# A change to a kernel

A Trainium2 kernel in raw Bass. Each change is traced through the code before it is run; then its result is given, and at the end why.

## The inputs

From the reference program:

~~~python
D_MODEL = 1024
BATCH = 1
SEQ = 512
DEPTH = 2
EPS = 1e-6
HEAD_DIM = 64
Q_BLOCK = 128
LRU_WIDTH = 512
LRU_BLOCKS = 8
LRU_BLOCK = LRU_WIDTH // LRU_BLOCKS
CONV_WIDTH = 4
LRU_C = 8.0
NSA_HEADS = 8
NSA_KV_GROUPS = 2
NSA_HPG = NSA_HEADS // NSA_KV_GROUPS
CMP_LEN = 32
CMP_STRIDE = 16
CMP_HIDDEN = 128
SLC_LEN = 64
SLC_TOPN = 8
WIN = 512
FORCE_SCORE = 1e4
DSA_HEADS = 16
DSA_KV_HEADS = 2
DSA_HPG = DSA_HEADS // DSA_KV_HEADS
IDX_HEADS = 8
IDX_DIM = 64
IDX_TOPK_MAX = 256
D_FF = -(-8 * D_MODEL // (3 * 256)) * 256
NSA_Q = NSA_HEADS * HEAD_DIM
NSA_KV = NSA_KV_GROUPS * HEAD_DIM
IN0_SIZES = (LRU_WIDTH, LRU_WIDTH, NSA_Q, NSA_KV, NSA_KV, NSA_KV, NSA_KV, NSA_KV, NSA_KV, NSA_HEADS * 3)
IN0 = sum(IN0_SIZES)
MIX0 = LRU_WIDTH + NSA_Q
IN1_SIZES = (DSA_HEADS * HEAD_DIM, DSA_KV_HEADS * HEAD_DIM, DSA_KV_HEADS * HEAD_DIM, IDX_HEADS * IDX_DIM, IDX_DIM, IDX_HEADS)
IN1 = sum(IN1_SIZES)
MIX1 = DSA_HEADS * HEAD_DIM
A_WIDTH = D_MODEL // 2
CHUNK = 128
BLOCK = 128
def setup_inputs(seed=0):
    out = dict(first_inputs(seed))
    for name, value in second_inputs(seed + 1).items():
        if name != "x":
            out[name + "_2"] = value
    return out
def setup_inputs(seed=0):
    import zlib
    import numpy as np
    out = dict(_drawn_inputs(seed))
    spreads = {}
    factors = {'l0_norm_mix': 3.32,
     'l0_norm_ffn': 2.95,
     'l0_mod_b': 2.993,
     'l0_conv_b': 4.936,
     'l0_lru_ba': 8.0,
     'l0_lru_bx': 8.0,
     'l0_cmp_pe_k': 7.447,
     'l0_cmp_w1_k': 2.783,
     'l0_cmp_w2_k': 2.684,
     'l1_norm_mix': 3.877,
     'l1_norm_ffn': 2.92,
     'l1_mod_b': 4.042,
     'even_norm_g_2': 3.423,
     'even_b_in_2': 3.221,
     'even_v_ln_g_2': 8.0,
     'even_v_ln_b_2': 8.0,
     'even_b_s_2': 6.364,
     'even_conv_b_2': 3.26,
     'even_conv_ln_g_2': 16.002,
     'even_conv_ln_b_2': 16.433,
     'odd_norm_g_2': 8.0,
     'ffn_norm_g_2': 3.054,
     'ffn_conv_b_2': 3.133,
     'final_norm_g_2': 8.092}
    for name, (base, spread) in spreads.items():
        noise = np.random.default_rng([zlib.crc32(name.encode()), seed]).standard_normal(out[name].shape)
        drawn = base * np.exp(spread * noise) if base else spread * noise
        out[name] = jnp.asarray(drawn.astype(out[name].dtype))
    for name, factor in factors.items():
        out[name] = (out[name] * factor).astype(out[name].dtype)
    return out
~~~

## The kernel

This version passes the check below. Parts that the changes do not touch are left out, as marked.

~~~python
from contextlib import ExitStack
import numpy as np
import concourse.bass as bass
from concourse import mybir
F32 = mybir.dt.float32
F32R = mybir.dt.float32r
ALU = mybir.AluOpType
ACT = mybir.ActivationFunctionType
AX_X = mybir.AxisListType.X
P = 128
D = 1024
T = 512
KB = D // P
QB = T // P
HD = 64
SCALE = HD ** -0.5
EPS = 1e-6
NEG = -1e30
TAKEN = -3e38
FF = 2816
FC = FF // P
PARTS = (8, 8, 6)
LRU = 512
LC = LRU // P
CMP_LEN, CMP_STRIDE, NCMP = 32, 16, (T - 32) // 16 + 1
TOPK = 128
IDX_HEADS = 8
TAPS_LRU, TAPS_CONV, TAPS_FFN = 4, 31, 3
RING = 4
LRU_C = 8.0
IDX_SCALE = HD ** -0.5
LOWEST = -3e38
MRING = 2
FFN_PANELS = 2 * FC + KB * len(PARTS)
P_AX = 0
P_AGATE = P_AX + LC
P_Q0 = P_AGATE + LC
P_KC, P_VC, P_KS, P_KW, P_VS, P_VW = range(P_Q0 + 4, P_Q0 + 10)
P_OUT0 = P_VW + 1
P_FFN0 = P_OUT0 + KB
P_QI = P_FFN0 + FFN_PANELS
P_KI = P_QI + 4
P_V1 = P_KI + 1
P_Q1 = P_V1 + 1
P_K1 = P_Q1 + KB
P_OUT1 = P_K1 + 1
P_FFN1 = P_OUT1 + KB
P_AG = P_FFN1 + FFN_PANELS
P_U = P_AG + 8
# ... lines 50 to 55 left out
P_OUT3 = P_V3 + KB
P_FFN3 = P_OUT3 + KB
N_PANELS = P_FFN3 + FFN_PANELS
MOD = 6 * KB
MOD_FIRST = 2 * KB
MOD_TWICE = 6
MOD_UNTIL = MOD_TWICE + (2 * MOD - MOD_FIRST - 2 * MOD_TWICE)
def mods_beside(p):
    if p < MOD_TWICE:
        return [MOD_FIRST + 2 * p, MOD_FIRST + 2 * p + 1]
    return [MOD_FIRST + MOD_TWICE + p] if p < MOD_UNTIL else []
COLS = {}
# ... lines 68 to 77 left out
N_COLS = _at
def build(nc, A):
    with ExitStack() as ctx:
        base = (nc.sbuf_base + 63) // 64 * 64
        place = [base]
        def sb(name, shape, dt=F32, at=None):
            size = int(np.prod(shape[1:])) * 4
            where = place[0] if at is None else at
            if at is None:
                place[0] += (size + 63) // 64 * 64
            return nc.alloc_sbuf_tensor_at(name, list(shape), dt, offset=where)
        def sem(name):
            return ctx.enter_context(nc.semaphore(name))
        bank = [ctx.enter_context(nc.psum_tensor(f"bank{n}", [P, 512], F32)) for n in range(8)]
        MODBANK = bank[7]
        x = sb("x", [P, KB, T])
        h_hi = sb("h_hi", [P, KB, T], F32R)
        h_lo = sb("h_lo", [P, KB, T], F32R)
        raw = sb("raw", [P, RING, KB * P])
        w_hi = sb("w_hi", [P, RING, KB * P], F32R)
        w_lo = sb("w_lo", [P, RING, KB * P], F32R)
        modraw = sb("modraw", [P, MRING, KB * P])
        cols = sb("cols", [P, N_COLS])
        ident = sb("ident", [P, P])
        ones = sb("ones", [P, P])
        swap = sb("swap", [P, P])
        modv = sb("modv", [P, 2 * MOD])
        gains = sb("gains", [P, 4 * KB])
        plain = sb("plain", [P, 2])
        csil = sb("csil", [P, KB])
        root = sb("root", [P, 2 * QB])
        mask = sb("mask", [P, QB, T])
        cmask = sb("cmask", [P, QB, 32])
        stat = sb("stat", [P, 3, 64])
        w_small = sb("w_small", [P, KB, 24])
        small = sb("small", [P, QB, 24])
        gx = place[0]
        g_hi = sb("g_hi", [P, KB, T], F32R)
        g_lo = sb("g_lo", [P, KB, T], F32R)
        vx = place[0]
        place[0] += 24 * 1024
        sx = place[0]
        place[0] += 24 * 1024
        assert place[0] <= nc.sbuf_usable_end
        def g(name, shape, kib, dt=F32):
            return sb(name, shape, dt, at=gx + int(kib * 1024))
        def v(name, shape, kib):
            return sb(name, shape, at=vx + int(kib * 1024))
        def s(name, shape, kib):
            return sb(name, shape, at=sx + int(kib * 1024))
# ... lines 128 to 142 left out
        ya = g("ya", [P, LC, T], 8.25)
        q0 = g("q0", [P, 4, T], 16.25)
        kcT = g("kcT", [P, T], 24.25)
        vcT = g("vcT", [P, T], 26.25)
        ksT = g("ksT", [P, T], 28.25)
        w1 = v("w1", [P, CMP_LEN, P], 0)
        kwT = v("kwT", [P, T], 16)
        w2 = v("w2", [P, 2, HD], 18)
        peT = v("peT", [HD, 2, CMP_LEN], 18.5)
        cbias = v("cbias", [P, 2], 18.75)
        hid = v("hid", [P, 2, 32], 18.8125)
        kcmp = v("kcmp", [P, 32], 19.0625)
        vcmp = v("vcmp", [32, P], 19.1875)
        vtok0 = v("vtok0", [P, QB, 256], 20)
        lruw = s("lruw", [P, 2, LC, P], 0)
        xc = s("xc", [P, LC, T], 4)
        inp = s("inp", [P, LC, T], 12)
        rt = axp
        rr = s("rr", [P, T], 20)
        ee = s("ee", [P, T], 22)
        sp = sb("sp", [P, 6, LC])
        cprob = s("cprob", [P, 2, 8, 32], 8)
        cst = s("cst", [P, 2, 4, 8], 10)
        cpT = s("cpT", [32, 8, P], 12)
        q1 = g("q1", [P, KB, T], 0)
        qi = g("qi", [P, 4, T], 16)
        kiT = g("kiT", [P, T], 24)
        k1T = g("k1T", [P, T], 26)
        v1t = g("v1t", [P, QB, P], 28)
        iacc = v("iacc", [P, QB - 1, T], 0)
        irel = v("irel", [P, 2, T], 6)
        top8 = v("top8", [P, 3, 8], 10)
        pad = g("pad", [P, 4, TAPS_CONV - 1 + T], 0)
        cout = g("cout", [P, 4, T], 8.5)
        u2 = g("u2", [P, 4, T], 16.5)
        v2t = v("v2t", [P, QB, 512], 0)
        wsT = v("wsT", [P, 8, P], 8)
        rows = v("rows", [P, 3, 512], 12)
        bs = v("bs", [P, 4, P], 18)
        lnst = v("lnst", [P, QB, 16], 20)
        sg = s("sg", [P, 2, T], 12)
        ysp = s("ysp", [P, 2, T], 16)
        q3 = g("q3", [P, KB, T], 0)
        k3 = g("k3", [P, KB, T], 16)
        v3t = v("v3t", [P, QB, D], 0)
        rope = v("rope", [P, 2, T], 16)
        rot = s("rot", [P, 2, T], 0)
        rot2 = s("rot2", [P, T], 4)
        raw_landed = [sem(f"raw_landed{n}") for n in range(RING)]
        mod_landed = [sem(f"mod_landed{n}") for n in range(MRING)]
        consts_landed = sem("consts_landed")
        x_landed = sem("x_landed")
        lru_landed = sem("lru_landed")
        w1_landed = sem("w1_landed")
        masks_landed = sem("masks_landed")
        layer2_landed = sem("layer2_landed")
        rope_landed = sem("rope_landed")
        small_landed = sem("small_landed")
        filled = sem("filled")
        hi_ready = sem("hi_ready")
        lo_ready = sem("lo_ready")
        panel_done = sem("panel_done")
        bank_free = sem("bank_free")
        mod_used = sem("mod_used")
        csil_ready = sem("csil_ready")
# ... lines 208 to 214 left out
        t_ready = sem("t_ready")
        h_hi_ready = sem("h_hi_ready")
        h_lo_ready = sem("h_lo_ready")
        x_norm = sem("x_norm")
        yout_ready = sem("yout_ready")
        yout_stored = sem("yout_stored")
        silu_ready = sem("silu_ready")
        cgate_ready = sem("cgate_ready")
        prod_ready = sem("prod_ready")
        f_hi_ready = sem("f_hi_ready")
        f_lo_ready = sem("f_lo_ready")
        score_ready = sem("score_ready")
        masked_ready = sem("masked_ready")
        exp_ready = sem("exp_ready")
        pt_done = sem("pt_done")
        pt_copied = sem("pt_copied")
        pv_done = sem("pv_done")
        o_done = sem("o_done")
        ot_done = sem("ot_done")
        ot_hi = sem("ot_hi")
        ot_lo = sem("ot_lo")
        spexp = sem("spexp")
        conv_ready = sem("conv_ready")
        lgate_done = sem("lgate_done")
        lsig_ready = sem("lsig_ready")
# ... lines 240 to 249 left out
        cmp_done = sem("cmp_done")
# ... lines 251 to 281 left out
        def col(name, n=0):
            at = COLS[name] + n
            return cols[:, at:at + 1]
        one, zero = plain[:, 0:1], plain[:, 1:2]
        H_OF = {0: 0, 1: 1, 2: 2, 3: 3, 5: 4, 7: 5, 8: 6, 9: 7}
        SQ_AT = [KB * r if r <= 6 else KB * r - 4 for r in range(12)]
        def gain(r, k):
            if r < 4:
                return gains[:, r * KB + k:r * KB + k + 1]
            return col({4: "final1", 5: "even", 7: "ffn2", 8: "odd", 9: "ffn3", 10: "final2"}[r], k)
        def shift(r, k):
            if r < 4:
                at = (r // 2) * MOD + (0 if r % 2 == 0 else 3 * KB) + k
                return modv[:, at:at + 1]
            return zero
        def out_gate(layer, ffn, n):
            if layer < 2:
                at = layer * MOD + (5 if ffn else 2) * KB + n
                return modv[:, at:at + 1]
            return one
        TURNS = ((QB - 1, 0), (QB - 2, 1))
        UNITS0 = [(i, c, b, br) for both in TURNS for br in (1, 2) for c in range(4) for b in range(2) for i in both]
        UNITS1 = [(i, c, b, 0) for both in TURNS for c in range(KB) for b in range(2) for i in both]
        U_AT = [0, len(UNITS0), len(UNITS0) + len(UNITS1)]
        def q_of(run, unit):
            i, c, b, _ = unit
            src = (q0, q1, q3)[run]
            return src[HD * b:HD * b + HD, c, P * i:P * i + P]
        def k_of(run, unit):
            i, c, b, br = unit
            rows_, n = slice(HD * b, HD * b + HD), P * (i + 1)
            if run == 0:
                return (ksT if br == 1 else kwT)[rows_, 0:n]
            return k1T[rows_, 0:n] if run == 1 else k3[rows_, c, 0:n]
        def head_of(run, unit):
            _, c, b, _ = unit
            return (c + 4 * b, c + KB * b, 2 * c + b)[run]
        def v_of(run, unit, j):
            _, c, b, br = unit
            if run == 0:
                return vtok0[:, j, P * (br - 1) + HD * b:P * (br - 1) + HD * b + HD]
            if run == 1:
                return v1t[:, j, HD * b:HD * b + HD]
            at = HD * head_of(run, unit)
            return v3t[:, j, at:at + HD]
        def o_of(run, unit):
            i, at = unit[0], HD * head_of(run, unit)
            return (orow if run == 0 else orow2)[:, i, at:at + HD]
        def block_out(run, i, f):
            return (orow if run == 0 else orow2)[:, i, P * f:P * f + P]
        ROUNDS = 2
        OT_WIDE = [2, 4, 4]
        OT_AT = [0, ROUNDS * QB, 2 * ROUNDS * QB]
        FIRST_OUT = [4, 0, 0]
        def turned(run):
            return MODBANK[:, 512 - P * OT_WIDE[run]:512]
        def rounds_at(n):
            out, half = [], len(UNITS1) // 2
            for turn_, both in enumerate(TURNS):
                for m, (i, r) in enumerate([(i, r) for i in both for r in range(ROUNDS)]):
                    when = half + 4 + 3 * m if turn_ == 0 else len(UNITS1)
                    if when == n:
                        out.append((2 * ROUNDS * turn_ + m, i, r))
            return out
        def done_for(m):
            return len(UNITS1) // 2 if m < 2 * ROUNDS else len(UNITS1)
        SBANK = (0, 1, 6)
        @block.sync
        def _(sp_):
            def load_raw(p, slot=None, after=None):
                if after is not None:
                    sp_.wait_ge(lo_ready, after)
                sp_.dma_start(raw[:, p % RING if slot is None else slot, :], A["panels"][p])\
                    .then_inc(raw_landed[p % RING if slot is None else slot], 16)
            def load_mod(q, slot, after=None):
                if after is not None:
                    sp_.wait_ge(mod_used, after)
                sp_.dma_start(modraw[:, slot, :], A["mods"][q]).then_inc(mod_landed[slot], 16)
            sp_.dma_start(cols[:, :], A["cols"]).then_inc(consts_landed, 16)
            for q in range(MOD_FIRST):
                load_mod(q, q % MRING, q - 1 if q >= MRING else None)
                if q >= MOD_FIRST - RING:
                    load_raw(q - (MOD_FIRST - RING))
            for p in range(MOD_TWICE):
                load_raw(p + RING, after=p + 1)
                for q in mods_beside(p):
                    load_mod(q, q % MRING, q - 1)
            q_first, n = mods_beside(MOD_TWICE)[0], (MOD_UNTIL - MOD_TWICE) // 4
            with sp_.Fori(0, n) as it:
                for j in range(4):
                    p = MOD_TWICE + j
                    load_raw(it * 4 + (p + RING), (p + RING) % RING, it * 4 + (p + 1))
                    load_mod(it * 4 + (q_first + j), (q_first + j) % MRING, it * 4 + (q_first + j - 1))
            p_first = MOD_UNTIL + RING
            n = (N_PANELS - p_first) // 4
            with sp_.Fori(0, n) as it:
                for j in range(4):
                    load_raw(it * 4 + (p_first + j), (p_first + j) % RING, it * 4 + (p_first + j - RING + 1))
            for p in range(p_first + 4 * n, N_PANELS):
                load_raw(p, after=p - RING + 1)
        @block.gpsimd
        def _(pool):
            def split_lo(p, slot):
                pool.wait_ge(hi_ready, p + 1)
                pool.tensor_tensor(w_lo[:, slot, :], raw[:, slot, :], w_hi[:, slot, :].bitcast(F32), ALU.subtract)\
                    .then_inc(lo_ready, 1)
            def split_from(p0, n):
                with pool.Fori(0, n // RING) as it:
                    for j in range(RING):
                        split_lo(it * RING + (p0 + j), (p0 + j) % RING)
                for p in range(p0 + n // RING * RING, p0 + n):
                    split_lo(p, p % RING)
            split_from(0, P_AG)
            pool.wait_ge(layer2_landed, 48)
            pool.affine_select(out=wsT[:, :, :], in_=wsT[:, :, :], compare_op=ALU.is_ge, fill=0.0, base=0,
                               pattern=[[0, 8], [1, P]], channel_multiplier=-1).then_inc(ws_masked, 1)
            split_from(P_AG, N_PANELS - P_AG)
        @block.tensor
        def _(pe):
            def three(out, w_h, w_l, m_h, m_l, start, stop):
                pe.matmul(out, w_h, m_h, start=start, stop=False)
                pe.matmul(out, w_h, m_l, start=False, stop=False)
                return pe.matmul(out, w_l, m_h, start=False, stop=stop)
            def mod_panel(q, slot, landed, out):
                pe.wait_ge(mod_landed[slot], landed)
                for k in range(KB):
                    m = pe.matmul(out, modraw[:, slot, P * k:P * k + P], csil[:, k:k + 1],
                                  start=(k == 0), stop=(k == KB - 1))
                m.then_inc(mod_used, 1)
            def mod_column(q):
                return MODBANK[:, 0:2 * MOD].rearrange("p (n o) -> p n o", o=1)[:, q, :]
            def panel(p, slot, m_hi, m_lo, nk=KB, moving=None, tokens=False):
                pe.wait_ge(lo_ready, p + 1)
                if not isinstance(p, int) or p >= RING:
                    pe.wait_ge(bank_free, p - RING + 1)
                if tokens:
                    if moving is not None:
# ... lines 419 to 431 left out
            def panels(p0, n, m_hi, m_lo, nk=KB, moving=None, tokens=False, mods=False):
                with pe.Fori(0, n // 4) as it:
                    for j in range(4):
                        panel(it * 4 + (p0 + j), (p0 + j) % RING, m_hi, m_lo, nk, moving if j == 0 else None, tokens)
                        if mods:
                            q = mods_beside(p0)[0] + j
                            mod_panel(None, q % MRING, it * 32 + 16 * (q // MRING + 1), mod_column(it * 4 + q))
                for p in range(p0 + n // 4 * 4, p0 + n):
                    panel(p, p % RING, m_hi, m_lo, nk, None, tokens)
            def with_mods(p):
                for q in mods_beside(p):
                    mod_panel(q, q % MRING, 16 * (q // MRING + 1), mod_column(q))
            def rstd(r):
                pe.wait_ge(acc_ready, r + 1)
                for j in range(QB):
                    m = pe.matmul(bank[4][:, j:j + 1], acc[:, P * j:P * j + P], ones[:, 0:1], start=True, stop=True)
                m.then_inc(sums_ready, 1)
                pe.wait_ge(diag_ready, r + 1)
                for j in range(QB):
                    m = pe.matmul(bank[5][:, P * j:P * j + P], ones[:, :], diag[:, j, :], start=True, stop=True)
                m.then_inc(rstd_ready, 1)
            def ffn(layer, p0, r):
                f, p = FC * layer, p0
                for n, size in enumerate(PARTS):
                    panels(p, 2 * size, h_hi, h_lo, moving=(h_lo_ready, KB * H_OF[r]) if n == 0 else None,
                           mods=p < MOD_UNTIL)
                    p += 2 * size
                    panels(p, KB, g_hi, g_lo, size, moving=(f_lo_ready, f), mods=p < MOD_UNTIL)
                    p += KB
                    f += size
            def attention(run):
                units, at = (UNITS0, UNITS1, UNITS1)[run], U_AT[run]
                def scores(n):
                    if n >= 3:
                        pe.wait_ge(masked_ready, at + n - 2)
                    w = P * (units[n][0] + 1)
                    pe.matmul(bank[SBANK[n % 3]][:, 0:w], q_of(run, units[n]), k_of(run, units[n]), start=True, stop=True)\
                        .then_inc(score_ready, 1)
                def turn(n):
                    pe.wait_ge(exp_ready, at + n + 1)
                    if n >= 2:
                        pe.wait_ge(pt_copied, at + n - 1)
                    for j in range(units[n][0] + 1):
                        m = pe.transpose(bank[2 + n % 2][:, P * j:P * j + P], prob[:, n % 3, P * j:P * j + P], ident[:, :])
                    m.then_inc(pt_done, 1)
                def values(n):
                    pe.wait_ge(pt_copied, at + n + 1)
                    if n >= 2:
                        pe.wait_ge(o_done, at + n - 1)
                    last = units[n][0]
                    for j in range(last + 1):
                        m = pe.matmul(bank[4 + n % 2][:, 0:HD], probT[:, n % 2, P * j:P * j + P], v_of(run, units[n], j),
                                      start=(j == 0), stop=(j == last))
                    m.then_inc(pv_done, 1)
                def turn_out(m, i, r):
                    pe.wait_ge(o_done, at + done_for(m))
                    if OT_AT[run] + m:
                        pe.wait_ge(ot_lo, OT_AT[run] + m)
                    wide = OT_WIDE[run]
                    for f in range(wide):
                        tr = pe.transpose(turned(run)[:, P * f:P * f + P], block_out(run, i, wide * r + f), ident[:, :])
                    tr.then_inc(ot_done, 1)
                for n in range(3):
                    scores(n)
                for n in range(len(units)):
                    turn(n)
                    if n + 3 < len(units):
                        scores(n + 3)
                    if n:
                        values(n - 1)
                    for m, i, r in rounds_at(n):
                        turn_out(m, i, r)
                values(len(units) - 1)
                for m, i, r in rounds_at(len(units)):
                    turn_out(m, i, r)
            def small_products(n):
                pe.wait_ge(small_landed, 16)
                for j in range(QB):
                    for k in range(KB):
                        for part in (h_hi, h_lo):
                            m = pe.matmul(bank[6][:, 32 * j:32 * j + n], part[:, k, P * j:P * j + P].bitcast(F32),
                                          w_small[:, k, 0:n], start=(k == 0 and part is h_hi),
                                          stop=(k == KB - 1 and part is h_lo))
                m.then_inc(gate_done, 1)
# ... lines 516 to 520 left out
            def lru_gates(c):
                pe.wait_ge(conv_ready, c + 1)
                pe.wait_ge(lru_landed, 16)
                if c:
                    pe.wait_ge(lsig_ready, 2 * c)
                for w in range(2):
                    m = pe.matmul(bank[4 + w][:, :], lruw[:, w, c, :], xc[:, c, :], start=True, stop=True)
                m.then_inc(lgate_done, 1)
            def hidden(kv, src):
                pe.wait_ge(w1_landed, 16 * (3 + kv))
                if kv:
# ... lines 532 to 543 left out
                for gr in range(2):
# ... lines 545 to 547 left out
                    else:
                        m = pe.matmul(bank[5][0:NCMP, HD * gr:HD * gr + HD], hid[:, gr, 0:NCMP], w2[:, 1, :],
                                      start=True, stop=True)
                m.then_inc(cmp_done, 1)
            for p in range(P_VS):
                panel(p, p % RING, h_hi, h_lo, moving=(h_lo_ready, 0) if p == 0 else None)
# ... lines 554 to 559 left out
            small_products(24)
            pe.wait_ge(bank_free, P_OUT0)
            pe.wait_ge(lsig_ready, 2 * LC)
            hidden(0, kcT)
            hidden(1, vcT)
            pe.wait_ge(cmp_ready, 2)
            for i in range(QB):
                if i:
                    pe.wait_ge(cmax_ready, i)
                for c in range(4):
                    for b in range(2):
                        rows_ = slice(HD * b, HD * b + HD)
                        m = pe.matmul(bank[b][:, 32 * c:32 * c + NCMP], q0[rows_, c, P * i:P * i + P], kcmp[rows_, 0:NCMP],
                                      start=True, stop=True)
                m.then_inc(cs_done, 1)
                pe.wait_ge(cexp_ready, i + 1)
                for hh in range(8):
                    m = pe.transpose(bank[2 + hh // 4][0:NCMP, P * (hh % 4):P * (hh % 4) + P],
                                     cprob[:, i % 2, hh, 0:NCMP], ident[:, :])
                m.then_inc(cpt_done, 1)
                pe.wait_ge(cpt_copied, 2 * i + 2)
                if i:
                    pe.wait_ge(co_done, i)
                for hh in range(8):
                    m = pe.matmul(bank[4][:, HD * hh:HD * hh + HD], cpT[0:NCMP, hh, :],
                                  vcmp[0:NCMP, HD * (hh % 2):HD * (hh % 2) + HD], start=True, stop=True)
                m.then_inc(cpv_done, 1)
            pe.wait_ge(co_done, QB)
            attention(0)
            for p in range(P_OUT0, P_OUT0 + KB):
                if p == P_OUT0:
                    pe.wait_ge(y_lo, LC)
                    pe.wait_ge(ot_lo, OT_AT[1])
                panel(p, p % RING, h_hi, h_lo)
                with_mods(p)
            rstd(1)
            ffn(0, P_FFN0, 1)
            rstd(2)
            for p in range(P_QI, P_V1):
                panel(p, p % RING, h_hi, h_lo, moving=(h_lo_ready, KB * H_OF[2]) if p == P_QI else None)
            panel(P_V1, P_V1 % RING, h_hi, h_lo, tokens=True)
            pe.wait_ge(small_landed, 32)
            small_products(8)
            pe.wait_ge(bank_free, P_V1)
            n = 0
            for i in range(1, QB):
                for hh in range(IDX_HEADS):
# ... lines 607 to 609 left out
                    pe.matmul(bank[4 + n % 2][:, 0:P * (i + 1)], qi[rows_, hh // 2, P * i:P * i + P],
                              kiT[rows_, 0:P * (i + 1)], start=True, stop=True).then_inc(idx_done, 1)
                    n += 1
            panels(P_Q1, KB + 1, h_hi, h_lo)
            pe.wait_ge(bank_free, P_OUT1)
            attention(1)
            pe.wait_ge(ot_lo, OT_AT[2])
# ... lines 617 to 643 left out
            def swapped(n):
                pe.wait_ge(rot_copied, n + 1)
                if n >= 2:
                    pe.wait_ge(rot_done, n - 1)
                pe.matmul(bank[4 + n % 2][:, :], swap[:, :], rot[:, n % 2, :], start=True, stop=True).then_inc(swap_done, 1)
# ... lines 649 to 654 left out
            for p in range(P_V3 + 1, P_OUT3):
                panel(p, p % RING, h_hi, h_lo, tokens=True)
            pe.wait_ge(bank_free, P_OUT3)
            pe.wait_ge(rot_done, 2 * KB)
            attention(2)
# ... lines 660 to 665 left out
        def _(act):
            def split_hi(p, slot=None, landed=None):
                if isinstance(p, int):
                    if p >= N_PANELS:
                        return
                    slot, landed = p % RING, 16 * (p // RING + 1)
                act.wait_ge(raw_landed[slot], landed)
                if not isinstance(p, int) or p >= RING:
                    act.wait_ge(panel_done, p - RING + 1)
                act.activation(w_hi[:, slot, :], raw[:, slot, :], ACT.Copy).then_inc(hi_ready, 1)
            def split_hi_loop(it, p):
                split_hi(it * 4 + p, p % RING, it * 16 + 16 * (p // RING + 1))
            def square(r, n, src):
                if n >= 2:
                    act.wait_ge(squares_added, SQ_AT[r] + n - 1)
                act.activation(sq[:, n % 2, :], src, ACT.Square).then_inc(squares_ready, 1)
            def take_root(r, width=D):
                act.wait_ge(sums_ready, r + 1)
                act.activation(root[:, 0:QB], bank[4][:, 0:QB], ACT.Sqrt, bias=EPS, scale=1.0 / width)\
                    .then_inc(root_ready, 1)
            def h_high(r):
                for k in range(KB):
                    act.wait_ge(t_ready, KB * H_OF[r] + k + 1)
                    act.activation(h_hi[:, k, :], tn[:, k % 2, :], ACT.Identity, bias=shift(r, k)).then_inc(h_hi_ready, 1)
            def project(p0, r):
                for n in range(KB):
                    split_hi(p0 + n + RING)
                    act.wait_ge(bank_free, p0 + n + 1)
                    square(r, n, x[:, n, :])
            def ffn(layer, p0, r):
# ... lines 696 to 720 left out
            def attention(run):
                units, at = (UNITS0, UNITS1, UNITS1)[run], U_AT[run]
                def copy_turned(n):
                    act.wait_ge(pt_done, at + n + 1)
                    if n >= 2:
                        act.wait_ge(pv_done, at + n - 1)
                    w = P * (units[n][0] + 1)
                    act.activation(probT[:, n % 2, 0:w], bank[2 + n % 2][:, 0:w], ACT.Copy).then_inc(pt_copied, 1)
                def out_high(m, i, r):
                    wide = OT_WIDE[run]
                    f = FIRST_OUT[run] + wide * r
                    act.wait_ge(ot_done, OT_AT[run] + m + 1)
                    act.activation(h_hi[:, f:f + wide, P * i:P * i + P],
                                   turned(run).rearrange("p (f t) -> p f t", f=wide), ACT.Copy).then_inc(ot_hi, 1)
                for n, unit in enumerate(units):
                    u, w = at + n, P * (unit[0] + 1)
                    act.wait_ge(masked_ready, u + 1)
                    if n >= 3:
                        act.wait_ge(pt_done, u - 2)
                    act.activation(prob[:, n % 3, 0:w], srow[:, n % 2, 0:w], ACT.Exp, bias=stat[:, 0, u % 64:u % 64 + 1],
                                   scale=SCALE, accum_out=stat[:, 1, u % 64:u % 64 + 1]).then_inc(exp_ready, 1)
                    if n:
                        copy_turned(n - 1)
                    for m, i, r in rounds_at(n):
                        out_high(m, i, r)
                copy_turned(len(units) - 1)
                for m, i, r in rounds_at(len(units)):
                    out_high(m, i, r)
# ... lines 749 to 770 left out
            for p in range(P_OUT0):
# ... lines 772 to 778 left out
                if p == 10:
                    act.wait_ge(bank_free, P_AGATE + LC)
                    for c in range(LC):
                        act.activation(ya[:, c, :], ya[:, c, :], ACT.Gelu_apprx_tanh).then_inc(agelu_ready, 1)
# ... lines 783 to 790 left out
            for kv in range(2):
# ... lines 792 to 794 left out
                else:
                    act.wait_ge(cmp_done, 1)
                act.activation(cbias[:, kv:kv + 1], bank[0][:, 64:65], ACT.Copy).then_inc(cbias_ready, 1)
                act.wait_ge(cbias_ready, kv + 1)
# ... lines 799 to 850 left out
            for c in range(4):
# ... lines 852 to 854 left out
                if c >= 2:
                    act.wait_ge(bank_free, p - 3)
                act.activation(sg[:, c % 2, :], bank[p % RING][:, :], ACT.Sigmoid, bias=col("bgg", c)).then_inc(sg_ready, 1)
                split_hi(p + RING)
            for p in range(P_U, P_V2 + 4):
                split_hi(p + RING)
            for c in range(4):
                act.wait_ge(bank_free, P_U + c + 1)
                act.activation(u2[:, c, :], u2[:, c, :], ACT.Gelu_apprx_tanh).then_inc(u_ready, 1)
            act.wait_ge(bank_free, P_V2 + 4)
            act.activation(v2t[:, :, :], v2t[:, :, :], ACT.Gelu_apprx_tanh).then_inc(v_gelu, 1)
            act.wait_ge(var_ready, 1)
# ... lines 867 to 906 left out
        def _(dve):
            MUL, ADD, SUB = ALU.mult, ALU.add, ALU.subtract
            def panel_ready(p):
                dve.wait_ge(panel_done, p + 1)
            def copy_out(p, out):
                panel_ready(p)
                dve.tensor_copy(out, bank[p % RING][:, :]).then_inc(bank_free, 1)
            def copy_tokens(p, out, at):
                panel_ready(p)
                dve.tensor_copy(out[:, :, at:at + P], bank[p % RING][:, :].rearrange("p (j n) -> p j n", j=QB))\
                    .then_inc(bank_free, 1)
            def add_square(r, n):
                dve.wait_ge(squares_ready, SQ_AT[r] + n + 1)
                if n == 0:
                    dve.tensor_copy(acc[:, :], sq[:, 0, :]).then_inc(squares_added, 1)
                else:
                    dve.drain()
                    dve.tensor_tensor(acc[:, :], acc[:, :], sq[:, n % 2, :], ADD).then_inc(squares_added, 1)
            def rstd(r):
                dve.drain()
                dve.sem_inc(acc_ready, 1)
                dve.wait_ge(root_ready, r + 1)
                dve.reciprocal(root[:, QB:2 * QB], root[:, 0:QB])
                dve.drain()
                for j in range(QB):
                    m = dve.tensor_scalar(diag[:, j, :], ident[:, :], root[:, QB + j:QB + j + 1], None, MUL)
                m.then_inc(diag_ready, 1)
                dve.wait_ge(rstd_ready, r + 1)
# ... lines 935 to 937 left out
                def low(k):
                    dve.wait_ge(h_hi_ready, at + k + 1)
                    dve.scalar_tensor_tensor(out=h_lo[:, k, :], in0=tn[:, k % 2, :], scalar=shift(r, k),
                                             in1=h_hi[:, k, :].bitcast(F32), op0=ADD, op1=SUB).then_inc(h_lo_ready, 1)
# ... lines 942 to 951 left out
            def add_x(p, n, scale_by):
                panel_ready(p)
                dve.scalar_tensor_tensor(out=x[:, n, :], in0=bank[p % RING][:, :], scalar=scale_by, in1=x[:, n, :],
                                         op0=MUL, op1=ADD).then_inc(bank_free, 1)
            def project(layer, p0, r, is_ffn=False):
                dve.drain()
                for n in range(KB):
                    add_x(p0 + n, n, out_gate(layer, is_ffn, n))
                    if n:
                        add_square(r, n - 1)
                add_square(r, KB - 1)
# ... lines 963 to 965 left out
                def w(what, at):
                    a = COLS[what] + at
                    return cols[:, a:a + FC].rearrange("p (n o) -> p n o", o=1)[:, n_col, :]
# ... lines 969 to 977 left out
            def ffn(layer, p0, r):
                f, p = FC * layer, p0
                for part, size in enumerate(PARTS):
                    dve.drain()
                    with dve.Fori(0, size // 2) as it:
                        for a in range(2):
# ... lines 984 to 991 left out
                            else:
                                n_col = it * 2 + (f - FC * layer + a)
                                conv3(layer, it, pg, 0, cgate[:, a, :], n_col).then_inc(bank_free, 1)
                                dve.drain()
                                dve.sem_inc(cgate_ready, 1)
                                conv3(layer, it, pu, 1, cval[:, :], n_col).then_inc(bank_free, 1)
                                dve.drain()
                                dve.wait_ge(silu_ready, it * 2 + (f + a + 1))
# ... lines 1000 to 1013 left out
            def attention(run):
                units, at = (UNITS0, UNITS1, UNITS1)[run], U_AT[run]
                def output(n):
                    u = at + n
                    i, c, b, br = units[n]
                    factor = stat[:, 2, u % 64:u % 64 + 1]
                    if run == 0:
                        g_at = 3 * head_of(0, units[n]) + br
                        dve.tensor_scalar(factor, factor, small[:, i, g_at:g_at + 1], None, MUL)
                        dve.drain()
                    dve.wait_ge(pv_done, u + 1)
                    o = o_of(run, units[n])
                    if run == 0:
                        dve.scalar_tensor_tensor(out=o, in0=bank[4 + n % 2][:, 0:HD], scalar=factor, in1=o,
                                                 op0=MUL, op1=ADD).then_inc(o_done, 1)
                    else:
                        dve.tensor_scalar(o, bank[4 + n % 2][:, 0:HD], factor, None, MUL).then_inc(o_done, 1)
                def invert(n):
                    u = (at + n) % 64
                    dve.wait_ge(exp_ready, at + n + 1)
                    dve.reciprocal(stat[:, 2, u:u + 1], stat[:, 1, u:u + 1])
                def out_low(m, i, r):
                    wide = OT_WIDE[run]
                    f = FIRST_OUT[run] + wide * r
                    dve.wait_ge(ot_hi, OT_AT[run] + m + 1)
                    dve.tensor_tensor(h_lo[:, f:f + wide, P * i:P * i + P],
                                      turned(run).rearrange("p (f t) -> p f t", f=wide),
                                      h_hi[:, f:f + wide, P * i:P * i + P].bitcast(F32), SUB).then_inc(ot_lo, 1)
                for n, unit in enumerate(units):
                    i = unit[0]
                    u, w = at + n, P * (i + 1)
                    if n >= 2:
                        invert(n - 2)
                    dve.wait_ge(score_ready, u + 1)
                    top = stat[:, 0, u % 64:u % 64 + 1]
                    dve.tensor_tensor_reduce(srow[:, n % 2, 0:w], bank[SBANK[n % 3]][:, 0:w], mask[:, i, 0:w], 1.0, LOWEST,
                                             ADD, ALU.max, top)
                    dve.drain()
                    dve.tensor_scalar(top, top, -SCALE, None, MUL).then_inc(masked_ready, 1)
                    if n >= 2:
                        output(n - 2)
                    for m, ii, r in rounds_at(n):
                        out_low(m, ii, r)
                for n in (len(units) - 2, len(units) - 1):
                    invert(n)
                    dve.drain()
                    output(n)
                for m, ii, r in rounds_at(len(units)):
                    out_low(m, ii, r)
                dve.drain()
            def add_mods(a, b):
                dve.wait_ge(mod_used, b)
                at = COLS["modb"]
                dve.tensor_tensor(modv[:, a:b], MODBANK[:, a:b], cols[:, at + a:at + b], ADD)
                dve.drain()
            def set_gains(r):
                at = (r // 2) * MOD + (1 if r % 2 == 0 else 4) * KB
                own = COLS[("g0mix", "g0ffn", "g1mix", "g1ffn")[r]]
                dve.scalar_tensor_tensor(out=gains[:, KB * r:KB * r + KB], in0=modv[:, at:at + KB], scalar=1.0,
                                         in1=cols[:, own:own + KB], op0=ADD, op1=MUL)
                dve.drain()
            dve.memset(ones[:, :], 1.0)
            dve.memset(plain[:, 0:1], 1.0)
            dve.memset(plain[:, 1:2], 0.0)
            dve.memset(axp[:, :, 0:TAPS_LRU - 1], 0.0)
            dve.drain()
            dve.sem_inc(filled, 1)
            lam = cols[:, COLS["lam"]:COLS["lam"] + LC]
            dve.wait_ge(consts_landed, 48)
            dve.tensor_scalar(sp[:, 2, :], lam, -1.0, None, MUL)
            dve.drain()
            dve.tensor_tensor(sp[:, 0, :], sp[:, 2, :], lam, ALU.max).then_inc(filled, 1)
            dve.wait_ge(spexp, 1)
            dve.tensor_scalar(sp[:, 2, :], sp[:, 1, :], 2.0, None, ADD)
            dve.drain()
            dve.reciprocal(sp[:, 3, :], sp[:, 2, :])
            dve.drain()
# ... lines 1091 to 1112 left out
            def lru_conv(c):
                dve.drain()
                dve.tensor_scalar(xc[:, c, :], axp[:, c, 0:T], col("lconv", c), col("lconvb", c), MUL, ADD)
                for k in range(1, TAPS_LRU):
                    dve.drain()
                    m = dve.scalar_tensor_tensor(out=xc[:, c, :], in0=axp[:, c, k:k + T], scalar=col("lconv", LC * k + c),
                                                 in1=xc[:, c, :], op0=MUL, op1=ADD)
                m.then_inc(conv_ready, 1)
# ... lines 1121 to 1140 left out
            for p in range(P_OUT0):
# ... lines 1142 to 1152 left out
                if 11 <= p < 11 + LC:
                    lru_scan(p - 11)
            dve.wait_ge(cmp_done, 1)
            dve.tensor_copy(kcmp[:, 0:NCMP], bank[4][:, 0:NCMP]).then_inc(cmp_ready, 1)
            dve.wait_ge(cmp_done, 2)
            dve.tensor_copy(vcmp[0:NCMP, :], bank[5][0:NCMP, 0:P]).then_inc(cmp_ready, 1)
            for c in range(LC):
# ... lines 1160 to 1221 left out
                    .then_inc(idx_added, 1)
            dve.drain()
            picks = [(i, n) for i in range(1, QB) for n in range(TOPK // 8)]
            def pick():
                i, n = picks.pop(0)
                score, best = iacc[:, i - 1, 0:P * (i + 1)], top8[:, n % 3, :]
                dve.max(best, score)
                dve.drain()
                dve.match_replace(out=score, in_to_replace=best, in_values=score, imm_value=TAKEN)
                dve.drain()
                if n == TOPK // 8 - 1:
                    dve.tensor_scalar(mask[:, i, 0:P * (i + 1)], score, TAKEN / 1.5, NEG, ALU.is_gt, MUL)
            for p in range(P_Q1, P_OUT1):
                copy_out(p, q1[:, p - P_Q1, :] if p < P_K1 else k1T[:, :])
                for _n in range(6):
                    if picks:
                        pick()
            while picks:
                pick()
            dve.drain()
            attention(1)
            project(1, P_OUT1, 3)
            norm_h(3)
            ffn(1, P_FFN1, 3)
            rstd(4)
            for k in range(KB):
# ... lines 1248 to 1263 left out
            def conv_taps(n):
                for _n in range(n):
                    if not taps:
                        return
                    k, c = taps.pop(0)
                    if c == 0:
                        dve.drain()
                    if k == 0:
                        dve.tensor_scalar(cout[:, c, :], pad[:, c, 0:T], col("cconv", c), col("cconvb", c), MUL, ADD)
                    else:
                        dve.scalar_tensor_tensor(out=cout[:, c, :], in0=pad[:, c, k:k + T], scalar=col("cconv", 4 * k + c),
                                                 in1=cout[:, c, :], op0=MUL, op1=ADD)
            for c in range(4):
                panel_ready(P_U + c)
                dve.tensor_scalar(u2[:, c, :], bank[(P_U + c) % RING][:, :], col("bu", c), None, ADD).then_inc(bank_free, 1)
                conv_taps(6)
            for n in range(4):
                p = P_V2 + n
                panel_ready(p)
                dve.tensor_tensor(v2t[:, :, P * n:P * n + P], bank[p % RING][:, :].rearrange("p (j n) -> p j n", j=QB),
                                  rows[:, 0:1, P * n:P * n + P].broadcast_to((P, QB, P)), ADD).then_inc(bank_free, 1)
                conv_taps(6)
            dve.wait_ge(v_gelu, 1)
# ... lines 1287 to 1333 left out
            def conv_low(c):
                dve.wait_ge(y_hi, LC + 4 + c + 1)
                dve.tensor_tensor(h_lo[:, 4 + c, :], ysp[:, c % 2, :], h_hi[:, 4 + c, :].bitcast(F32), SUB)\
                    .then_inc(y_lo, 1)
# ... lines 1338 to 1350 left out
            def rotate(n):
                out = q3[:, n, :] if n < KB else k3[:, n - KB, :]
                dve.wait_ge(swap_done, n + 1)
                dve.drain()
                dve.tensor_tensor(rot2[:, :], bank[4 + n % 2][:, :], rope[:, 1, :], MUL).then_inc(rot_done, 1)
                dve.drain()
                dve.tensor_tensor(out, out, rot2[:, :], ADD)
            for p in range(P_Q3, P_V3):
                n = p - P_Q3
                out = q3[:, n, :] if n < KB else k3[:, n - KB, :]
                dve.wait_ge(rot_copied, n + 1)
                dve.tensor_tensor(out, bank[p % RING][:, :], rope[:, 0, :], MUL).then_inc(bank_free, 1)
                if n:
                    rotate(n - 1)
# ... lines 1365 to 1378 left out
def panel_arrays(w):
    kb, nb = w.shape[0] // P, w.shape[1] // P
    out = np.zeros((nb, P, KB, P), np.float32)
    out[:, :, 0:kb] = w.reshape(kb, P, nb, P).transpose(2, 1, 0, 3)
    return out.reshape(nb, P, KB * P)
def pairs(w, n_pairs):
    return np.ascontiguousarray(w.reshape(w.shape[0], 2, n_pairs, HD).transpose(0, 2, 1, 3).reshape(w.shape[0], -1))
def ffn_panels(wg, wu, wd):
    g, u, out, at = panel_arrays(wg), panel_arrays(wu), [], 0
    for size in PARTS:
        both = np.stack([g[at:at + size], u[at:at + size]], axis=1).reshape(2 * size, P, KB * P)
        out += [both, panel_arrays(wd[P * at:P * (at + size)])]
        at += size
    return out
# ... lines 1393 to 1416 left out
    def c(v_):
        v_ = v_.reshape(-1, P)
        return v_.T
# ... lines 1420 to 1434 left out
    def per_k(w_):
        return w_.reshape(KB, P, -1).transpose(1, 0, 2)
# ... lines 1437 to 1455 left out
    seen = ((t - k >= 0) & (t - k <= 128)).astype(int)
    for dilation in (4, 16):
        seen = seen + ((t >= k) & ((t - k) % dilation == 0))
# ... lines 1459 to 1471 left out
def kernel(**inputs):
    import concourse.bacc as bacc
    from concourse.bass_utils import run_bass_kernel_spmd
    arrays = laid_out(inputs)
    nc = bacc.Bacc("TRN2", target_bir_lowering=False, num_devices=1)
    A = {k: nc.dram_tensor(f"in_{k}", list(v.shape), mybir.dt.from_np(v.dtype), kind="ExternalInput").ap()
         for k, v in arrays.items()}
    A["out"] = nc.dram_tensor("out_0", [KB, P, T], F32, kind="ExternalOutput").ap()
    build(nc, A)
    r = run_bass_kernel_spmd(nc, [{f"in_{k}": v for k, v in arrays.items()}], core_ids=[0])
    out = r.results[0]["out_0"]
    return np.ascontiguousarray(out.reshape(D, T).T.reshape(1, T, D))
~~~

## The check

Each version is built for the chip and then run in the instruction-level simulator with its race detector on. The run must end, and the outputs must be finite and agree with the reference within bounds. A version can fail by a data race, a semaphore race, a deadlock, NaN or inf, wrong values, a read of memory that it has not written, or a refusal by the build. The simulator fills memory that was never written with NaN and refuses most reads of bytes that still belong to an earlier tile.

## Change 1, to the kernel above

~~~diff
--- before.py
+++ after.py
@@ -94,8 +94,10 @@
         h_hi = sb("h_hi", [P, KB, T], F32R)
         h_lo = sb("h_lo", [P, KB, T], F32R)
         raw = sb("raw", [P, RING, KB * P])
+        mx = place[0] + 2 * RING * KB * P * 4
         w_hi = sb("w_hi", [P, RING, KB * P], F32R)
         w_lo = sb("w_lo", [P, RING, KB * P], F32R)
+        assert place[0] == mx
         modraw = sb("modraw", [P, MRING, KB * P])
         cols = sb("cols", [P, N_COLS])
         ident = sb("ident", [P, P])
@@ -104,6 +106,7 @@
         modv = sb("modv", [P, 2 * MOD])
         gains = sb("gains", [P, 4 * KB])
         plain = sb("plain", [P, 2])
+        own_half = sb("own_half", [P, 2])
         csil = sb("csil", [P, KB])
         root = sb("root", [P, 2 * QB])
         mask = sb("mask", [P, QB, T])
@@ -154,6 +157,7 @@
         kcmp = v("kcmp", [P, 32], 19.0625)
         vcmp = v("vcmp", [32, P], 19.1875)
         vtok0 = v("vtok0", [P, QB, 256], 20)
+        k0pad = v("k0pad", [P, 2, 2, T], 0)
         lruw = s("lruw", [P, 2, LC, P], 0)
         xc = s("xc", [P, LC, T], 4)
         inp = s("inp", [P, LC, T], 12)
@@ -167,7 +171,7 @@
         q1 = g("q1", [P, KB, T], 0)
         qi = g("qi", [P, 4, T], 16)
         kiT = g("kiT", [P, T], 24)
-        k1T = g("k1T", [P, T], 26)
+        k1pad = sb("k1pad", [P, 2, T], at=mx)
         v1t = g("v1t", [P, QB, P], 28)
         iacc = v("iacc", [P, QB - 1, T], 0)
         irel = v("irel", [P, 2, T], 6)
@@ -185,6 +189,7 @@
         q3 = g("q3", [P, KB, T], 0)
         k3 = g("k3", [P, KB, T], 16)
         v3t = v("v3t", [P, QB, D], 0)
+        k3pad = sb("k3pad", [P, 2, 2, T], at=mx)
         rope = v("rope", [P, 2, T], 16)
         rot = s("rot", [P, 2, T], 0)
         rot2 = s("rot2", [P, T], 4)
@@ -224,6 +229,7 @@
         f_hi_ready = sem("f_hi_ready")
         f_lo_ready = sem("f_lo_ready")
         score_ready = sem("score_ready")
+        keys_padded = sem("keys_padded")
         masked_ready = sem("masked_ready")
         exp_ready = sem("exp_ready")
         pt_done = sem("pt_done")
@@ -304,15 +310,17 @@
         UNITS1 = [(i, c, b, 0) for both in TURNS for c in range(KB) for b in range(2) for i in both]
         U_AT = [0, len(UNITS0), len(UNITS0) + len(UNITS1)]
         def q_of(run, unit):
-            i, c, b, _ = unit
-            src = (q0, q1, q3)[run]
-            return src[HD * b:HD * b + HD, c, P * i:P * i + P]
+            i, c, _, _ = unit
+            return (q0, q1, q3)[run][:, c, P * i:P * i + P]
+        def pair_at(unit):
+            i, c, _, _ = unit
+            return KB * (i not in TURNS[0]) + c
         def k_of(run, unit):
             i, c, b, br = unit
-            rows_, n = slice(HD * b, HD * b + HD), P * (i + 1)
+            n = P * (i + 1)
             if run == 0:
-                return (ksT if br == 1 else kwT)[rows_, 0:n]
-            return k1T[rows_, 0:n] if run == 1 else k3[rows_, c, 0:n]
+                return k0pad[:, br - 1, b, 0:n]
+            return k1pad[:, b, 0:n] if run == 1 else k3pad[:, pair_at(unit) % 2, b, 0:n]
         def head_of(run, unit):
             _, c, b, _ = unit
             return (c + 4 * b, c + KB * b, 2 * c + b)[run]
@@ -391,11 +399,28 @@
                         split_lo(it * RING + (p0 + j), (p0 + j) % RING)
                 for p in range(p0 + n // RING * RING, p0 + n):
                     split_lo(p, p % RING)
-            split_from(0, P_AG)
+            split_from(0, P_OUT0 + RING)
+            pool.wait_ge(cmp_done, 2)
+            pool.wait_ge(bank_free, P_OUT0)
+            for br, src in enumerate((ksT, kwT)):
+                for b in range(2):
+                    pool.tensor_scalar(k0pad[:, br, b, :], src[:, :], own_half[:, b:b + 1], None, ALU.mult)
+            pool.drain()
+            pool.sem_inc(keys_padded, 1)
+            split_from(P_OUT0 + RING, P_AG - P_OUT0 - RING)
             pool.wait_ge(layer2_landed, 48)
             pool.affine_select(out=wsT[:, :, :], in_=wsT[:, :, :], compare_op=ALU.is_ge, fill=0.0, base=0,
                                pattern=[[0, 8], [1, P]], channel_multiplier=-1).then_inc(ws_masked, 1)
-            split_from(P_AG, N_PANELS - P_AG)
+            split_from(P_AG, P_OUT3 + RING - P_AG)
+            pool.wait_ge(bank_free, P_OUT3)
+            for g_ in range(2 * KB):
+                if g_ >= 2:
+                    pool.wait_ge(score_ready, U_AT[2] + 4 * (g_ - 1))
+                for b in range(2):
+                    pool.tensor_scalar(k3pad[:, g_ % 2, b, :], k3[:, g_ % KB, :], own_half[:, b:b + 1], None, ALU.mult)
+                pool.drain()
+                pool.sem_inc(keys_padded, 1)
+            split_from(P_OUT3 + RING, N_PANELS - P_OUT3 - RING)
         @block.tensor
         def _(pe):
             def three(out, w_h, w_l, m_h, m_l, start, stop):
@@ -464,6 +489,8 @@
                 def scores(n):
                     if n >= 3:
                         pe.wait_ge(masked_ready, at + n - 2)
+                    if run == 2 and n % 4 == 0:
+                        pe.wait_ge(keys_padded, 2 + pair_at(units[n]))
                     w = P * (units[n][0] + 1)
                     pe.matmul(bank[SBANK[n % 3]][:, 0:w], q_of(run, units[n]), k_of(run, units[n]), start=True, stop=True)\
                         .then_inc(score_ready, 1)
@@ -585,6 +612,7 @@
                                   vcmp[0:NCMP, HD * (hh % 2):HD * (hh % 2) + HD], start=True, stop=True)
                 m.then_inc(cpv_done, 1)
             pe.wait_ge(co_done, QB)
+            pe.wait_ge(keys_padded, 1)
             attention(0)
             for p in range(P_OUT0, P_OUT0 + KB):
                 if p == P_OUT0:
@@ -1075,6 +1103,10 @@
             dve.memset(ones[:, :], 1.0)
             dve.memset(plain[:, 0:1], 1.0)
             dve.memset(plain[:, 1:2], 0.0)
+            dve.memset(own_half[:, :], 0.0)
+            dve.drain()
+            for b in range(2):
+                dve.memset(own_half[HD * b:HD * b + HD, b:b + 1], 1.0)
             dve.memset(axp[:, :, 0:TAPS_LRU - 1], 0.0)
             dve.drain()
             dve.sem_inc(filled, 1)
@@ -1231,8 +1263,17 @@
                 dve.drain()
                 if n == TOPK // 8 - 1:
                     dve.tensor_scalar(mask[:, i, 0:P * (i + 1)], score, TAKEN / 1.5, NEG, ALU.is_gt, MUL)
+            dve.memset(k1pad[HD:P, 0, :], 0.0)
+            dve.memset(k1pad[0:HD, 1, :], 0.0)
             for p in range(P_Q1, P_OUT1):
-                copy_out(p, q1[:, p - P_Q1, :] if p < P_K1 else k1T[:, :])
+                if p < P_K1:
+                    copy_out(p, q1[:, p - P_Q1, :])
+                else:
+                    panel_ready(p)
+                    for b in range(2):
+                        m = dve.tensor_copy(k1pad[HD * b:HD * b + HD, b, :], bank[p % RING][HD * b:HD * b + HD, :])
+                    dve.drain()
+                    dve.sem_inc(bank_free, 1)
                 for _n in range(6):
                     if picks:
                         pick()
~~~

### Trace

1. The diff, in order.
   - `mx` names the byte after `w_lo`, where `modraw` starts, and an assert checks it.
   - `own_half` [P,2] is a new 64-byte slot.
   - `k0pad` [P,2,2,T] sits at v 0, over `w1`.
   - `k1T` goes, and `k1pad` [P,2,T] sits at `mx`.
   - `k3pad` [P,2,2,T] also sits at `mx`.
   - `keys_padded` is a new semaphore.
   - `q_of` and `k_of` become 128 rows deep, and `pair_at` is new.
   - Pool splits are cut at P_OUT0+RING and P_OUT3+RING, with padding work between.
   - PE gains waits on `keys_padded`.
   - DVE fills `own_half` and `k1pad`, and releases the K1 bank by `drain` and `sem_inc`.

2. Addresses. `w_hi` and `w_lo` are each 4*1024*4 = 16384 bytes, a multiple of 64, so `place[0]` has grown by 32768 = 2*RING*KB*P*4 and the assert holds. `modraw` is 2*1024*4 = 8192 bytes. `k3pad` is 2*2*512*4 = 8192 and `k1pad` 4096, so both end inside `modraw`. `k0pad` is 8192 bytes, v 0 to 8 KiB; `kwT` starts at 16 KiB and `vtok0` at 20. Growth is 64 bytes and N_COLS is not printed, so no total is formed.

3. Arithmetic. `own_half` is zeroed, drained, then set to 1.0 at rows 64b..64b+63 of column b (starts 0 and 64). `k0pad[:, br, b, :]` is the keys on head half b and zero on the other. q rows hold heads b=0 and b=1 in the two halves, so contraction over 128 rows gives the old 64-row sum plus zeros. Both q halves are written by whole-bank copies and are finite. Columns 0:n are unchanged.

4. Is `own_half` ordered before Pool reads it? Pool never waits on `filled`, but waits `bank_free >= P_OUT0` = 18. DVE reaches those increments after the `drain` that precedes `sem_inc(filled, 1)`. Ordered. Pool takes an SBUF [P,1] fp32 scalar and SBUF operands, and touches no PSUM.

5. Can Pool stall the first part? Panel numbers: P_KS=14, P_KW=15, P_OUT0=18, so `split_from(0, 22)` covers panels 0..21. Panel 21 needs `hi_ready` 22, and ACT's split needs `panel_done` 18, which panels 0..17 supply. The ACT body of `for p in range(P_OUT0)` is partly left out; `project` resumes at p0+n+RING = 22, which places 18..21 before it. PE then runs `hidden(0)`, `hidden(1)` with no further `lo_ready`, so `cmp_done` reaches 2. Pool pads and signals 1; PE waits 1 before `attention(0)`. Panel 22's split needs `panel_done` 19, after that attention anyway. No cycle.

6. Does `k0pad` overwrite live bytes? `w1` is last read by `hidden(1)`, whose final matmul gives `cmp_done` 2. The Trainium skill (TensorE page) states that matmuls complete in program order, so earlier `w1` reads are over. Its loads had landed by the `w1_landed` wait. `ksT` and `kwT` come from panels 14 and 15, covered by `bank_free` 18. `iacc` later reuses v 0; DVE reaches it through panels PE issues after `attention(0)`.

7. Do `orow`, `srow`, `prob` or `probT` lie at v 0..8 KiB in layer 0? Their definitions are in left-out lines 128 to 142. The printed layout has `cprob` at s 8, `cst` at s 10 and `cpT` at s 12 live beside `orow`, leaving s 0..8 for the 8 KiB `orow`; that is compatible with the new placement but is not proof. This stays a residual uncertainty.

8. `modraw` against `k1pad`. Mods finish beside p=73: q = 16+6+73 = 95. DVE's memsets come before panel P_Q1 = 100, after DVE has consumed panels up to 99, whose matmuls follow the mod matmuls. The last mod DMAs were waited on by those matmuls. The sync loop runs (74-6)//4 = 17 trips exactly, so no later load lands there.

9. `k1pad` filling. The memsets cover rows 64..127 of half 0 and rows 0..63 of half 1; the copies cover the complement. All 1024 columns on all partitions are written. At P_K1 = 108 the two copies read bank 0, then `drain` and `sem_inc(bank_free, 1)`. One increment replaces one, so the count is 109 = P_OUT1, which PE awaits before `attention(1)`. The drain retires memsets and copies before the signal. The skill's PSUM page warns against a bare trailing nop but accepts an increment behind a drain.

10. Layer 3 group order. UNITS1 lists, per turn and c, four units: (b0,i0),(b0,i1),(b1,i0),(b1,i1). TURNS is ((3,0),(2,1)), so `pair_at` = 8*turn + c = n//4. n=0 gives 0, n=28 gives 7, n=32 gives 8, n=60 gives 15. Slot is `pair_at % 2`, same as Pool's `g_ % 2`; c equals `g_ % KB`.

11. Handshake. UNITS0 has 2*2*4*2*2 = 64 entries and UNITS1 64, so U_AT[2] = 128. PE at n=0 waits `keys_padded` 2: one from layer 0, one for g=0. At n=4 it waits 3. Pool at g=2 waits `score_ready` 132, all four scores of group 0, the last reader of slot 0. At g=9 it waits 160, groups 0..7. At g=15 it waits 184, groups 0..13. PE at n=60 waits 17, Pool's last signal. Pool never needs a score from the group PE is blocked on, so there is no cycle.

12. Is `k3` rotated before Pool reads it? `bank_free` in the Q3 loop fires before the rotation's final add, and `rot_done` also precedes that add. Pool waits P_OUT3, which includes the V3 copies. The adds for k3[0..6] (rotate 8..14) lie inside the Q3 loop, before the V3 copies. For k3[7] the last rotate is in left-out lines 1365 to 1378. Pool reads it first at g=7, after `score_ready` 152, i.e. n=23; that score waited `masked_ready` 128+21, made by DVE inside `attention(2)` behind drains. Ordered wherever the last rotate sits before the attention.

13. `k3pad` over `k1pad`: Pool writes after `bank_free` P_OUT3, far beyond `attention(1)`. Later FFN writes over `k3` follow PE's panels, after PE's wait for 17. Pool's remaining splits start at P_OUT3+4, whose `hi_ready` needs `panel_done` P_OUT3+1, after attention. The split totals meet: 22+163 = 185 = P_AG, then up to N_PANELS.

14. Pool's cores: each padding instruction reads and writes its own partitions, and reads nothing that an earlier Pool instruction wrote on another core. The `drain` precedes each `sem_inc`. `keys_padded` has one producer.

15. No fault is found. The riskiest new access is Pool rewriting `k3pad` slots during `attention(2)`, closed by `pool.wait_ge(score_ready, U_AT[2] + 4 * (g_ - 1))` with PE's `keys_padded` wait. The unseen buffer placements of step 7 are the main doubt. The forecast is a pass.

Verdict before the run: it passes the check (chance of passing: 86 in 100).

### Result

The version passed the check.

## Why change 1 passed

A near version failed with a data race:

~~~text
RaceCondition: Serialization hazard (Pool instruction with Q7 core 4 writing SBUF partitions 64-79 then Pool instruction with Q7 core 0 writing SBUF partitions 64-79): the earlier instruction is Pool instruction #31 and engine Pool is only synchronized with Pool instructions through #27 when the current instruction issues; two Q7 cores both reading, or both writing, the same 16 SBUF partitions at the same time can corrupt data and hang the Pool engine (seen on trn2 hardware). Make the Pool engine wait for the earlier instruction's completion before it issues the current one.
Earlier instruction:
[cut]
~~~

From that version to this one:

~~~diff
--- before.py
+++ after.py
@@ -107,4 +107,5 @@
         gains = sb("gains", [P, 4 * KB])
         plain = sb("plain", [P, 2])
+        own_half = sb("own_half", [P, 2])
         csil = sb("csil", [P, KB])
         root = sb("root", [P, 2 * QB])
@@ -402,9 +403,7 @@
             pool.wait_ge(cmp_done, 2)
             pool.wait_ge(bank_free, P_OUT0)
-            pool.memset(k0pad[HD:P, :, 0, :], 0.0)
-            pool.memset(k0pad[0:HD, :, 1, :], 0.0)
             for br, src in enumerate((ksT, kwT)):
                 for b in range(2):
-                    m = pool.tensor_copy(k0pad[HD * b:HD * b + HD, br, b, :], src[HD * b:HD * b + HD, :])
+                    pool.tensor_scalar(k0pad[:, br, b, :], src[:, :], own_half[:, b:b + 1], None, ALU.mult)
             pool.drain()
             pool.sem_inc(keys_padded, 1)
@@ -415,11 +414,9 @@
             split_from(P_AG, P_OUT3 + RING - P_AG)
             pool.wait_ge(bank_free, P_OUT3)
-            pool.memset(k3pad[HD:P, :, 0, :], 0.0)
-            pool.memset(k3pad[0:HD, :, 1, :], 0.0)
             for g_ in range(2 * KB):
                 if g_ >= 2:
                     pool.wait_ge(score_ready, U_AT[2] + 4 * (g_ - 1))
                 for b in range(2):
-                    m = pool.tensor_copy(k3pad[HD * b:HD * b + HD, g_ % 2, b, :], k3[HD * b:HD * b + HD, g_ % KB, :])
+                    pool.tensor_scalar(k3pad[:, g_ % 2, b, :], k3[:, g_ % KB, :], own_half[:, b:b + 1], None, ALU.mult)
                 pool.drain()
                 pool.sem_inc(keys_padded, 1)
@@ -1107,4 +1104,8 @@
             dve.memset(plain[:, 0:1], 1.0)
             dve.memset(plain[:, 1:2], 0.0)
+            dve.memset(own_half[:, :], 0.0)
+            dve.drain()
+            for b in range(2):
+                dve.memset(own_half[HD * b:HD * b + HD, b:b + 1], 1.0)
             dve.memset(axp[:, :, 0:TAPS_LRU - 1], 0.0)
             dve.drain()
~~~

The place most likely to break was Pool's padding of one partition half. The deciding rule is the message's: two Q7 cores must not both read, or both write, the same 16 SBUF partitions at once. Cores are counted from the operand's start partition. In the near version `pool.memset(k0pad[HD:P, :, 0, :], 0.0)` starts at 64, so core 0 writes 64-79. The full-height `w_lo` splits of `split_lo` start at 0, so core 4 writes 64-79.

The message's ids fit. `pool.wait_ge(bank_free, P_OUT0)` (18) covers the splits of panels 0..17, while panels 18..21 remain uncovered. That is four instructions, the distance from #27 to #31. The pair is therefore likely the split of panel 21 and that memset, although they touch different buffers.

Here `pool.tensor_scalar(k0pad[:, br, b, :], src[:, :], own_half[:, b:b + 1], None, ALU.mult)` and its `k3pad` twin start at 0 and span 128 partitions. So do `split_lo` and the `wsT` select. Core k therefore always holds the same 16 partitions. The half selection moved into the values of `own_half`, which DVE fills before `bank_free` can reach 18. DVE's own half-height memsets are not on Q7 cores.

On a chip. No chip run of this version is shown, and a pass in the simulator leaves that open.

The trace in hindsight. The forecast was right. Step 14 decided the relevant point: "each padding instruction reads and writes its own partitions". It holds, but the step reached it through stale reads across cores. It never counted cores from each operand's start partition and did not compare the padding with the preceding splits, which is the hazard the near run shows. Step 15 ranked the `k3pad` handshake as riskiest; that count (132 at g=2, 184 at g=15, 17 signals) recounts correctly.

Step 3 is wrong in one detail: `q3` is written by the full-height multiply with `rope` and the add in `rotate`, not by whole-bank copies; both halves are still written, so its conclusion holds. Step 7 rested on left-out placements and guessed at `orow`. Step 5 rested partly on ACT's left-out loop body, and step 12 on the left-out last rotate. The pass settles these three for the simulator only.

To carry over. When Pool work is added on part of the partitions, count Q7 cores from each operand's start partition and compare with the Pool instructions still unfinished before it, even where the buffers differ. Keeping every Pool operand at the same start and span, with a per-partition scalar to select rows, avoided the hazard here.
